# A change to a kernel

A Trainium2 kernel in raw Bass. Each change is traced through the code before it is run; then its result is given, and at the end why.

## The inputs

From the reference program:

~~~python
D_MODEL = 1024
BATCH = 1
SEQ = 512
DEPTH = 1
ATTN_HEADS = 8
ATTN_HEAD_DIM = 64
ATTN_WIDTH = ATTN_HEADS * ATTN_HEAD_DIM
IDX_HEADS = 8
IDX_DIM = 64
TOPK_MAX = 256
Q_BLOCK = 128
REL_BUCKETS = 32
REL_MAX_DISTANCE = 128
RWKV_HEADS = 8
RWKV_HEAD_DIM = 64
RWKV_WIDTH = RWKV_HEADS * RWKV_HEAD_DIM
DECAY_LORA = 64
AAA_LORA = 64
GATE_LORA = 160
FFN_HIDDEN = ((8 * D_MODEL + 3 * 256 - 1) // (3 * 256)) * 256
RMS_EPS = 1e-6
GN_EPS = 64e-5
ATTN_SPLITS = (ATTN_WIDTH, ATTN_WIDTH, ATTN_WIDTH, IDX_HEADS * IDX_DIM, IDX_DIM, IDX_HEADS)
RWKV_SPLITS = (RWKV_WIDTH, RWKV_WIDTH, RWKV_WIDTH, DECAY_LORA, AAA_LORA, GATE_LORA)
ATTN_IN = sum(ATTN_SPLITS)
RWKV_IN = sum(RWKV_SPLITS)
GATE_IN = 2 * D_MODEL
IN_WIDTH = ATTN_IN + RWKV_IN + GATE_IN
_first_inputs = first_inputs
_narrow_inputs = first_inputs
CHUNK = 64
D_RNN = 1280
RNN_HEADS = 20
RNN_HEAD_DIM = D_RNN // RNN_HEADS
CONV_WIDTH = 4
LRU_C = 8.0
D_SGU = 1024
SGU_GROUPS = 8
SGU_BLOCK = 128
N_BRANCH = 2
def setup_inputs(seed=0):
    out = dict(first_inputs(seed))
    for name, value in second_inputs(seed + 1).items():
        if name != "x":
            out[name + "_2"] = value
    for name, value in third_inputs(seed + 2).items():
        if name != "x":
            out[name + "_3"] = value
    return out
def setup_inputs(seed=0):
    import zlib
    import numpy as np
    out = dict(_drawn_inputs(seed))
    spreads = {}
    factors = {'norm_mix_g_2': 2.677,
     'lru_lambda_2': 82.104,
     'a_log_3': 2.977,
     'g_norm_mlp_3': 2.869,
     'conv_w_2': 26.448,
     'conv_b_2': 55.36,
     'lru_w_a_2': 29.344,
     'lru_b_a_2': 64.0,
     'lru_w_x_2': 25.672,
     'lru_b_x_2': 64.0,
     'w_branch_a_2': 8.0}
    for name, (base, spread) in spreads.items():
        noise = np.random.default_rng([zlib.crc32(name.encode()), seed]).standard_normal(out[name].shape)
        drawn = base * np.exp(spread * noise) if base else spread * noise
        out[name] = __import__('jax').numpy.asarray(drawn.astype(out[name].dtype))
    for name, factor in factors.items():
        out[name] = (out[name] * factor).astype(out[name].dtype)
    return out
~~~

## The kernel

This version passes the check below. Parts that the changes do not touch are left out, as marked.

~~~python
from contextlib import ExitStack
import numpy as np
import concourse.bass as bass
from concourse import mybir
F32 = mybir.dt.float32
F32R = mybir.dt.float32r
ALU = mybir.AluOpType
ACT = mybir.ActivationFunctionType
P = 128
T = 512
NT = T // P
D = 1024
DC = D // P
HD = 64
# ... lines 15 to 92 left out
    def up(self, sem):
        self.made[sem.name] = self.made.get(sem.name, 0) + 1
        return 1
    def own(self, sem):
        return self.made[sem.name]
    def next(self, sem, k=1):
        self.seen[sem.name] = self.seen.get(sem.name, 0) + k
        return self.seen[sem.name]
def program(nc, a, out):
    ctx = ExitStack()
    with ctx:
# ... lines 104 to 118 left out
        work = ctx.enter_context(nc.sbuf_tensor("work", [P, NW * T], F32))
        work_r = [nc.alloc_sbuf_tensor_at(f"work_r{g}", [P, min(GROUP, NW - g * GROUP) * T], F32R,
                                          offset=work_at + g * GROUP * T * 4) for g in range(-(-NW // GROUP))]
        bank = [ctx.enter_context(nc.psum_tensor(f"bank{i}", [P, T], F32)) for i in range(8)]
        sems = {}
        def S(name):
            if name not in sems:
                sems[name] = ctx.enter_context(nc.semaphore(name))
            return sems[name]
        psum_for = {"act": S("psum_for_act"), "dve": S("psum_for_dve"),
                    "act_beside": S("beside_for_act"), "dve_beside": S("beside_for_dve")}
        evac_by = {"act": S("evac_by_act"), "dve": S("evac_by_dve"),
                   "act_beside": S("beside_by_act"), "dve_beside": S("beside_by_dve")}
        landed = [S(f"slab_landed_{i}") for i in range(RING)]
        def W(i, n=1):
            if i >= NW:
                g, k = divmod(i - NW, DC)
                return (x_raw if g else xh_plain)[:, k:k + n, :].rearrange("p c t -> p (c t)")
            return work[:, i * T:(i + n) * T]
# ... lines 138 to 150 left out
        def V(name, i=0):
            at = VEC[name][0] + i
            return vec[:, at:at + 1]
# ... lines 154 to 161 left out
        pair = C("pair")
# ... lines 163 to 194 left out
        HIGH_2 = list(range(29, 29 + RC + 8))
# ... lines 196 to 205 left out
        entries = {
            "in_a": (32, "mix1", list(range(40, 48)), list(range(48, 56)), (56, 57, 58)),
            "up1_0": (0, "ffn1", list(range(32, 40)), [50, 51, 52, 53, 54, 55, 60, 61], (48, 49, 58)),
            "in_b": (0, "mix2", list(range(24, 32)), list(range(32, 40)), (40, 41, 42)),
            "up2_0": (0, "ffn2", list(range(37, 45)), [24, 25, 26, 27, 28, 45, 46, 47], (48, 49, 58)),
            "in_m": (0, None, list(range(40, 48)), list(range(48, 56)), (56, 57, 58)),
            "up3_0": (0, "ffn3", list(range(26, 34)), list(range(40, 48)), (48, 49, 50)),
            "end": (0, None, None, None, (48, 49, 50)),
        }
        TWICE = (59, 60, 61)
        IN_ATTENTION, IN_SEQUENCE, IN_MLSTM, IN_GLA, IN_LEVEL, IN_STATE = 4, 0, 6, 1, 0, 8
# ... lines 217 to 223 stand in the diff
        SHIFT_FROM = 16
        GLA_STEPS = [(h, half) for h in range(4) for half in (256, 128, 64, 32, 16, 8, 4, 2, 1, 0)]
        WEIGHTS = (32, 45)
        ROW, ROW_WORK = 58, 59
        VALUES = (60, 61, 16, 17)
        handed_at = {}
# ... lines 230 to 234 left out
        def _(pe):
            n = Count()
            handed = {"act": 0, "dve": 0, "act_beside": 0, "dve_beside": 0}
# ... lines 238 to 240 left out
            def hand(b, who):
                handed[who] += 1
                last[b] = (evac_by[who], handed[who])
                return 1
            def mark(stage):
                handed_at[stage] = dict(handed)
# ... lines 247 to 253 left out
            def dense(stage, n_slabs, kc, moving, whos, ready):
                handed_at[stage] = dict(handed)
# ... lines 256 to 259 left out
                def some(i, count, first):
                    for j in range(count):
# ... lines 262 to 266 left out
                        else:
                            pe.wait_ge(evac_by[who_of[j]], hand0[who_of[j]] + rank[j] + 1 +
# ... lines 269 to 286 left out
                for g in range(n_slabs):
                    w = who_of[g % RING]
                    handed[w] += 1
                    last[g % RING] = (evac_by[w], handed[w])
# ... lines 291 to 312 left out
            def merge(name, nb, high, low, n_tiles):
                layout = merge_slabs[name]
                mark(name)
# ... lines 316 to 360 left out
            def sum_tiles(tiles, b, who, lhsT, ready=None):
                if last[b]:
                    pe.wait_ge(*last[b])
                for k, t in enumerate(tiles):
                    if ready is not None:
                        pe.wait_ge(ready, n.next(ready))
                    ins = pe.matmul(bank[b][:, :], lhsT, t, start=(k == 0), stop=(k == len(tiles) - 1))
                ins.then_inc(psum_for[who], hand(b, who))
                return last[b]
# ... lines 370 to 516 left out
            steps = [(i, h) for i in range(NT) for h in range(8)]
            def logits(g):
                i, h = steps[g]
# ... lines 520 to 525 left out
            for p in range(A_ALONE, 32):
                if p == 31:
                    mark("attention")
# ... lines 529 to 532 left out
                if p in A_SUMS:
                    c = 2 * A_SUMS.index(p)
                    for e in range(2):
                        sum_tiles([W(48 + c + e)], 4 + e, "act", pair, S("qk_square"))
                if p in A_FLIPS:
                    if p == A_FLIPS[0]:
                        pe.wait_ge(S("table_back"), n.next(S("table_back"), 16))
                    c = 2 * A_FLIPS.index(p)
                    flips((c, c + 1))
                    if p == A_FLIPS[-1]:
                        mark("flipped")
                if p in A_VALUES:
                    if p == A_VALUES[0]:
                        pe.wait_ge(S("qk_normed"), n.next(S("qk_normed"), 8))
                    for e in range(2):
                        t = 2 * A_VALUES.index(p) + e
                        turn([(W(8 + c)[:, t * P:(t + 1) * P], c * P) for c in range(4)], 4 + e, "act")
                if p in A_SCORES:
                    if p == A_SCORES[0]:
                        pe.wait_ge(*last[A_TILES.index(31) % RING])
                        turn([(W(31)[:, t * P:(t + 1) * P], t * P) for t in range(NT)], 4, "dve")
                    g = 2 * A_SCORES.index(p)
                    for e in range(2):
                        index_score(1 + (g + e) // 8, (g + e) % 8)
            def turn_probs(g):
                i, h = steps[g]
                pe.wait_ge(S("probs_ready"), n.next(S("probs_ready")))
                turned[g] = turn([(W(57 + g % 2)[:, s * P:(s + 1) * P], s * P) for s in range(i + 1)], 6, "act")
            def values(g):
                i, h = steps[g]
                r = slice(HD * (h % 2), HD * (h % 2) + HD)
                pe.wait_ge(*turned[g])
                if last[7]:
                    pe.wait_ge(*last[7])
                for s in range(i + 1):
# ... lines 568 to 605 stand in the diff
            pe.wait_ge(S("operands_ready_2"), n.next(S("operands_ready_2")))
            ar = W(0, 8).rearrange("p (c n s t) -> p c n s t", c=4, n=NT, s=2)
            half = [slice(0, HD), slice(HD, P)]
            pairs = [(c, par) for c in range(4) for par in range(2)]
            cols = lambda c, par: slice((2 * c + par) * HD, (2 * c + par + 1) * HD)
            turned_at, inverse_at = {}, {}
            def masked_products(ch, heads):
# ... lines 613 to 621 left out
                if 7 in heads:
                    mark(f"products{ch}")
            def turn_operands(ch):
                cs = slice(ch * P, (ch + 1) * P)
                turned_at[ch] = [turn([(W(src + c)[:, cs], c * P) for c in range(4)], b, "act_beside")
# ... lines 627 to 645 left out
            def inverse_times(ch):
# ... lines 647 to 655 left out
                ins.then_inc(psum_for["act_beside"], hand(2, "act_beside"))
            def outputs(ch):
# ... lines 658 to 665 left out
                for c, par in pairs:
                    ins = pe.matmul(at(c, par), W(30)[:, cols(c, par)],
                                    W(PRODUCTS[ch % 2] + 2 * c + par)[:, 3 * P:4 * P], start=False, stop=(c == 3))
                    if c == 3:
                        ins.then_inc(psum_for["act_beside"], hand(par, "act_beside"))
# ... lines 671 to 698 left out
            mark("groupnorm")
            for c in range(4):
                if last[4 + c % 2]:
                    pe.wait_ge(*last[4 + c % 2])
                pe.matmul(bank[4 + c % 2][:, :], pair, W(58 + c), start=True, stop=True)\
                    .then_inc(psum_for["dve"], hand(4 + c % 2, "dve"))
            for c in range(4):
                sum_tiles([W(40 + c)], 6 + c % 2, "act", pair, S("y_square"))
# ... lines 707 to 734 left out
            pe.wait_ge(evac_by["act"], handed["act"])
# ... lines 736 to 1007 left out
        def _(act):
# ... lines 1009 to 1012 left out
            def high_part(s, i=0):
                slot = s % RING
                act.wait_ge(landed[slot], i * 16 + 16 * (s // RING + 1))
                act.copy(slab_high[:, slot, :], slab[:, slot, :]).then_inc(S("slab_high"), 1)
# ... lines 1017 to 1038 left out
            def send_gate():
# ... lines 1040 to 1046 left out
                act.copy(staging[:, s, :], bank[t % 4][:, :]).then_inc(S("gate_out"), 1)
# ... lines 1048 to 1059 left out
            def copy_tiles(stage, total, dst, fn=None):
                base = tiles(stage)
                def evacuate(i, b):
                    act.wait_ge(psum_for["act"], i * RING + (base + b + 1))
                    if fn is None:
                        act.copy(dyn(dst, i * RING + b), bank[b][:, :]).then_inc(evac, 1)
# ... lines 1066 to 1075 left out
            def x_tile(stage, c, sem, value):
# ... lines 1077 to 1088 left out
                if high:
                    act.wait_ge(S("raw_gained"), n.next(S("raw_gained")))
                    act.copy(WR(high[c]), W(low[c])).then_inc(S("raw_high"), n.up(S("raw_high")))
# ... lines 1092 to 1098 left out
            def norm(stage):
# ... lines 1100 to 1118 left out
                if entries[stage][2]:
                    for c in range(DC):
                        act.wait_ge(S("xn_raw"), n.next(S("xn_raw")))
                        act.copy(xh[:, c, :], x_raw[:, c, :]).then_inc(S("xn_high"), n.up(S("xn_high")))
                        if c in (3, 7):
                            high_next()
            def relu_up(stage, k):
                if stage in entries:
                    for t in range(RING):
                        act.wait_ge(evac_by["dve"], handed_at[f"{stage}_entry"]["dve"] + t + 1)
# ... lines 1129 to 1141 left out
            def silu_up(stage, k):
                if stage in entries:
                    for q in range(2):
                        act.wait_ge(evac_by["dve"], handed_at[f"{stage}_entry"]["dve"] + 2 * q + 1)
# ... lines 1146 to 1177 left out
            eps[1e-6], eps[64e-6], eps[64e-5], eps["one"], eps["kk"] = SM(300), SM(301), SM(302), SM(303), SM(304)
            def x_high(c):
                _, _, high, low, _ = entries["in_a"]
                act.wait_ge(S("raw_gained"), n.next(S("raw_gained")))
                act.copy(WR(high[c]), W(low[c])).then_inc(S("raw_high"), n.up(S("raw_high")))
# ... lines 1183 to 1202 left out
            act.wait_ge(evac_by["dve"], handed_at["in_a_entry"]["dve"] + RING)
            def bias_table():
                for o, b, w in ((W(57), 6, T), (W(58), 7, P)):
                    act.wait_ge(psum_for["act"], n.next(psum_for["act"]))
                    act.copy(o[0:8, 0:w], bank[b][0:8, 0:w]).then_inc(evac, n.up(evac))
# ... lines 1208 to 1216 left out
            for p in range(A_ALONE, 32):
                high_next()
                act.wait_ge(psum_for["act"], n.next(psum_for["act"]))
                act.copy(W(A_TILES[p]), bank[p % RING][:, :]).then_inc(evac, n.up(evac))
# ... lines 1221 to 1229 left out
                if p in A_SUMS:
                    c = 2 * A_SUMS.index(p)
                    for e in range(2):
                        bias, scale = (eps[6.4e-05], 1.0) if c < 4 else (eps[1e-06], 1.0 / HD)
                        act.wait_ge(psum_for["act"], n.next(psum_for["act"]))
                        act.activation(W(48 + c + e), bank[4 + e][:, :], ACT.Ln, bias=bias, scale=scale)\
# ... lines 1236 to 1241 left out
                if p in A_FLIPS:
                    for e in range(2):
                        act.wait_ge(psum_for["act"], n.next(psum_for["act"]))
                        act.copy(W(40 + 2 * A_FLIPS.index(p) + e), bank[6 + e][:, :]).then_inc(evac, n.up(evac))
                if p in A_VALUES:
                    if p == A_VALUES[0]:
                        act.wait_ge(S("qk_normed"), n.next(S("qk_normed"), 8))
                    for e in range(2):
                        act.wait_ge(psum_for["act"], n.next(psum_for["act"]))
                        act.copy(W(48 + 2 * A_VALUES.index(p) + e), bank[4 + e][:, :]).then_inc(evac, n.up(evac))
                if p in A_SCORES:
                    for e in range(2):
                        index_relu(2 * A_SCORES.index(p) + e)
            steps = [(i, h) for i in range(NT) for h in range(8)]
            act.wait_ge(S("relu_used"), n.next(S("relu_used"), 2))
            def exps(g):
                i, h = steps[g]
                b = g % 2
                act.wait_ge(S("logits_ready"), n.next(S("logits_ready")))
                act.activation(W(57 + b)[:, 0:(i + 1) * P], W(57 + b)[:, 0:(i + 1) * P], ACT.Exp, bias=SM(200 + b),
# ... lines 1262 to 1264 left out
            def turned(g):
                i, h = steps[g]
                act.wait_ge(psum_for["act"], n.next(psum_for["act"]))
                act.copy(W(59 + g % 2)[:, 0:(i + 1) * P], bank[6][:, 0:(i + 1) * P]).then_inc(evac, n.up(evac))
                act.wait_ge(evac, n.own(evac))
            def valued(g):
                i, h = steps[g]
                r = slice(HD * (h % 2), HD * (h % 2) + HD)
                act.wait_ge(psum_for["act"], n.next(psum_for["act"]))
                act.copy(W(32 + h // 2)[r, i * P:(i + 1) * P], bank[7][r, 0:P]).then_inc(evac, n.up(evac))
            def key_squares():
                for c in range(4):
# ... lines 1277 to 1317 stand in the diff
                act.activation(SM(4 * c, 4), w3(44 + c)[:, :, 63], ACT.Exp, scale=-EXPM05).then_inc(chain, n.up(chain))
                act.wait_ge(chain, n.own(chain))
                act.activation(W(40 + c), W(40 + c), ACT.Exp, scale=-EXPM05)\
                    .then_inc(S("decays_ready"), n.up(S("decays_ready")))
                act.activation(W(44 + c), W(48 + c), ACT.Exp, scale=-EXPM05)\
                    .then_inc(S("decays_ready"), n.up(S("decays_ready")))
                act.wait_ge(S("decays_ready"), n.own(S("decays_ready")))
# ... lines 1325 to 1330 stand in the diff
                    act.copy(o[0:HD], at[0:HD, :, 0:HD]).then_inc(S("blocks_packed"), n.up(S("blocks_packed")))
                    act.copy(o[HD:P], at[HD:P, :, HD:P]).then_inc(S("blocks_packed"), n.up(S("blocks_packed")))
            two = lambda hf: slice(hf * 256, (hf + 1) * 256)
            def start_copies(x, first):
                for hf in range(2):
                    act.wait_ge(psum_for["act"], n.next(psum_for["act"]))
                    act.copy(W(x)[:, two(hf)], bank[first + hf][:, 0:256]).then_inc(evac, n.up(evac))
            def level_copies(lv, tt):
                r = slice(HD if lv == 6 else 0, P)
                for hf in range(2):
                    act.wait_ge(psum_for["act"], n.next(psum_for["act"]))
                    act.copy(W(tt)[r, two(hf)], bank[4 + hf][r, 0:256]).then_inc(evac, n.up(evac))
            def whole_copies(xT, whole):
                for r in (slice(0, HD), slice(HD, P)):
# ... lines 1345 to 1351 stand in the diff
                pack_blocks([W3(PRODUCTS[ch % 2], 8)[:, :, 0:P]], PACKED[ch % 2], 8)
                start_copies(LEVEL_X[ch % 2], 6)
            def inverse_times():
                act.wait_ge(for_beside, n.next(for_beside))
                act.mul(W(56), bank[2][:, :], -1.0).then_inc(by_beside, n.up(by_beside))
            def outputs(ch):
                for par in range(2):
                    r = slice(HD * par, HD * par + HD)
                    act.wait_ge(for_beside, n.next(for_beside))
                    act.copy(yv[r, :, ch * P:(ch + 1) * P], bank[par][r, :].rearrange("p (c t) -> p c t", c=4))\
                        .then_inc(by_beside, n.up(by_beside))
            def branch_highs(tiles_, high, low):
                for c in tiles_:
                    act.copy(WR(high[c]), W(low + c)).then_inc(S("branch_high"), n.up(S("branch_high")))
# ... lines 1366 to 1372 left out
            for ch in range(NT):
# ... lines 1374 to 1383 left out
                for dst, b in ((28, 0), (29, 1), (30, 2)):
                    act.wait_ge(for_beside, n.next(for_beside))
                    act.copy(W(dst), bank[b][:, :]).then_inc(by_beside, n.up(by_beside))
# ... lines 1387 to 1391 left out
            act.wait_ge(by_beside, n.own(by_beside))
            gates_back(1, 8, a["x"])
            for c in range(4):
                act.wait_ge(evac_by["dve"], handed_at["groupnorm"]["dve"] + c + 1)
                act.activation(W(40 + c), W(58 + c), ACT.Square).then_inc(S("y_square"), n.up(S("y_square")))
            for c in range(4):
                act.wait_ge(psum_for["act"], n.next(psum_for["act"]))
                act.activation(W(44 + c), bank[6 + c % 2][:, :], ACT.Ln, bias=eps[0.00064], scale=1.0 / HD)\
# ... lines 1400 to 1404 left out
            def merge(name, block_no, sg, high, low, n_branch, x_from, merged):
# ... lines 1406 to 1410 left out
                elif block_no == 2:
# ... lines 1412 to 1416 left out
                for j in range(DC):
# ... lines 1418 to 1420 left out
                    if j + 1 < DC:
                        if j:
                            act.wait_ge(evac_by["dve"], handed_at[name]["dve"] + nb * j)
# ... lines 1424 to 1426 left out
                    act.activation(W(sg + nb * (j % 2), nb), W(sg + nb * (j % 2), nb), ACT.Sigmoid)\
                        .then_inc(S("sigmoids_ready"), n.up(S("sigmoids_ready")))
                    if j:
                        act.wait_ge(S("merged_ready"), n.next(S("merged_ready")))
                        act.copy(xh[:, j - 1, :], W(merged + j - 1))\
                            .then_inc(S("merged_high"), n.up(S("merged_high")))
                act.wait_ge(S("merged_ready"), n.next(S("merged_ready")))
                act.copy(xh[:, DC - 1, :], W(merged + DC - 1))\
# ... lines 1435 to 1437 left out
            for q in range(2):
                act.wait_ge(evac_by["dve"], handed_at["in_b_entry"]["dve"] + 2 * q + 2)
# ... lines 1440 to 1455 left out
            for c in range(RC):
                act.wait_ge(psum_for["act"], n.next(psum_for["act"]))
                act.activation(W(31 + c), bank[4][:, :], ACT.Sigmoid, bias=V("ba", c)).then_inc(evac, n.up(evac))
                act.wait_ge(psum_for["act"], n.next(psum_for["act"]))
                act.activation(W(c), bank[5][:, :], ACT.Sigmoid, bias=V("bx", c)).then_inc(evac, n.up(evac))
            act.wait_ge(evac, n.own(evac))
            act.wait_ge(S("softplus_ready"), n.next(S("softplus_ready")))
            for c in range(RC):
                act.activation(W(41 + c), W(31 + c), ACT.Tanh, scale=SM(20 + c)).then_inc(chain, n.up(chain))
# ... lines 1465 to 1496 left out
            act.activation(W(45), bank[5][:, :], ACT.Ln, bias=eps[1e-06], scale=1.0 / D).then_inc(evac, n.up(evac))
# ... lines 1498 to 1501 left out
            for t in range(NT):
                for hf in range(2):
                    act.wait_ge(psum_for["act"], n.next(psum_for["act"]))
                    act.copy(W(37 + 2 * t + hf), bank[6 + hf][:, :]).then_inc(evac, n.up(evac))
# ... lines 1506 to 1517 left out
            for t in range(18 - RING):
# ... lines 1519 to 1522 left out
                act.copy(W(12 + t if t < 6 else t - 6), bank[t % RING][:, :]).then_inc(evac, 1)
# ... lines 1524 to 1526 left out
            act.wait_ge(evac_by["dve"], handed_at["in_m_entry"]["dve"] + RING)
            act.activation(W(18)[0:4, :], W(16)[0:4, :], ACT.Identity, bias=V("bi")[0:4]).then_inc(chain, n.up(chain))
            act.activation(W(19)[0:4, :], W(17)[0:4, :], ACT.Identity, bias=V("bf")[0:4]).then_inc(chain, n.up(chain))
# ... lines 1530 to 1537 left out
            for c in range(4):
                act.activation(W(12 + c), W(12 + c), ACT.Sigmoid).then_inc(chain, n.up(chain))
            act.wait_ge(psum_for["act"], n.next(psum_for["act"]))
            act.copy(SM(100, 16), bank[4][:, 0:16]).then_inc(evac, n.up(evac))
            act.wait_ge(evac, n.own(evac))
            for t in range(NT):
                act.wait_ge(psum_for["act"], n.next(psum_for["act"]))
                act.copy(W(25 + t), bank[4 + t % 2][:, :]).then_inc(evac, n.up(evac))
# ... lines 1546 to 1556 left out
            def floor_copy(h):
                act.wait_ge(psum_for["act"], n.next(psum_for["act"]))
                act.copy(W(FLOOR[h % 2]), bank[6][:, :]).then_inc(evac, n.up(evac))
                act.wait_ge(evac, n.own(evac))
            def rates():
                act.activation(W(17)[32:36, :], W(17)[32:36, :], ACT.Sigmoid)\
                    .then_inc(S("beta_ready"), n.up(S("beta_ready")))
                act.wait_ge(S("beta_ready"), n.own(S("beta_ready")))
            def decays():
# ... lines 1566 to 1572 left out
                act.activation(SM(60)[32:36], V("alog")[32:36], ACT.Exp).then_inc(chain, n.up(chain))
# ... lines 1574 to 1612 left out
            act.activation(W(18, 4), W(18, 4), ACT.Ln, bias=eps["one"]).then_inc(S("lf_parts"), n.up(S("lf_parts")))
# ... lines 1614 to 1616 left out
            for t in range(NT):
                act.wait_ge(psum_for["act"], n.next(psum_for["act"]))
                act.copy(W(22 + t), bank[6 + t % 2][:, :]).then_inc(evac, n.up(evac))
# ... lines 1620 to 1625 left out
            def head_square(h):
                act.wait_ge(psum_for["act"], n.next(psum_for["act"]))
                act.copy(W(37 + h), bank[7][:, :]).then_inc(evac, n.up(evac))
# ... lines 1629 to 1650 left out
            act.activation(W(37, 4), W(37, 4), ACT.Ln, bias=eps[1e-06], scale=1.0 / P).then_inc(chain, n.up(chain))
# ... lines 1652 to 1663 left out
            for c in range(8):
                act.wait_ge(psum_for["act"], n.next(psum_for["act"]))
                act.activation(W(c), bank[4 + c % 2][:, :], ACT.Ln, bias=eps[1e-06]).then_inc(evac, n.up(evac))
# ... lines 1667 to 1670 left out
            for t in range(16 - FIRST_D):
# ... lines 1672 to 1674 left out
                act.copy(W(FIRST_D + t), bank[t % RING][:, :]).then_inc(evac, 1)
# ... lines 1676 to 1687 left out
            for t in range(NT):
                act.wait_ge(psum_for["act"], n.next(psum_for["act"]))
                act.copy(W(VALUES[t]), bank[4 + t % 2][:, :]).then_inc(evac, n.up(evac))
            early[1] = (32 + EARLY_M + EARLY_L) * DC + sum(IN_GDN)
            send_gates(0, early[1] // DC)
            for t in range(NT):
                act.wait_ge(psum_for["act"], n.next(psum_for["act"]))
                act.copy(W(18 + t), bank[4 + t % 2][:, :]).then_inc(evac, n.up(evac))
# ... lines 1696 to 1707 left out
            for ch in range(NT):
                act.wait_ge(psum_for["act"], n.next(psum_for["act"]))
                act.copy(W(40), bank[5][:, :]).then_inc(evac, n.up(evac))
# ... lines 1711 to 1731 left out
        def _(dve):
# ... lines 1733 to 1832 left out
            def split_hidden(p, h0, i, per, b, first=0):
# ... lines 1834 to 1838 left out
                dve.tensor_tensor(low, raw, plain(high), ALU.subtract).then_inc(S("hidden_split"), 1)
# ... lines 1840 to 1858 left out
            def squared_up(stage, p, k):
# ... lines 1860 to 1864 left out
                a0, h0 = handed_at[stage]["act"], hidden[0]
                low = W3(hidden_at(p)[1], 8)
                s0 = n.made.get(S("hidden_square").name, 0)
                with dve.Fori(0, k // RING) as i:
                    for b in range(RING):
                        dve.wait_ge(evac_by["act"], i * RING + (a0 + b + 1))
# ... lines 1871 to 1876 left out
            def gated_up(stage, p, k):
# ... lines 1878 to 1882 left out
                a0, h0, base = handed_at[stage]["act"], hidden[0], handed_at[stage]["dve"]
                low = W3(hidden_at(p)[1], 8)
                with dve.Fori(0, k // 2) as i:
                    for q in range(2):
                        dve.wait_ge(evac_by["act"], i * 2 + (a0 + q + 1))
# ... lines 1888 to 1906 left out
            def merge(name, nb, sg, out_at, tmp):
# ... lines 1908 to 1912 left out
                for j in range(DC):
                    dve.wait_ge(S("sigmoids_ready"), n.next(S("sigmoids_ready")))
                    for g in range(nb):
                        first = name == "w_merge1"
                        dve.wait_ge(psum_for["dve"], base + (MERGE_1.index((j, g)) if first else nb * j + g) + 1)
# ... lines 1918 to 1961 left out
            for p in range(DC // 2):
# ... lines 1963 to 1967 left out
                for c in (2 * p, 2 * p + 1):
                    dve.wait_ge(S("raw_high"), n.next(S("raw_high")))
                    dve.tensor_tensor(WR(low[c]), W(low[c]), plain(WR(high[c])), ALU.subtract)\
# ... lines 1971 to 1978 left out
            for c in range(8):
                dve.wait_ge(S("qk_rstd"), n.next(S("qk_rstd")))
                dve.scalar_tensor_tensor(W(c), W(c), V("qg" if c < 4 else "kg"), W(48 + c), ALU.mult, ALU.mult)\
# ... lines 1982 to 1988 left out
            def add_score(i, h):
                w = (i + 1) * P
                sc = work[:, mask_at[i]:mask_at[i] + w]
                dve.wait_ge(evac_by["act"], scored[8 * (i - 1) + h])
# ... lines 1993 to 2022 left out
            steps = [(i, h) for i in range(NT) for h in range(8)]
            def add_max(g):
                i, h = steps[g]
# ... lines 2026 to 2035 left out
            def scale_probs(g):
                i, h = steps[g]
# ... lines 2038 to 2044 left out
            for g in range(len(steps)):
                if g + 1 < len(steps):
                    add_max(g + 1)
                scale_probs(g)
                if picked[NT - 1] < PICKS:
                    top_k(NT - 1, 1)
                k = g - SHIFT_FROM
                if 0 <= k < len(shift_tiles):
                    t = shift_tiles[k]
# ... lines 2054 to 2075 stand in the diff
                    .then_inc(chain, n.up(chain))
                dve.wait_ge(chain, n.own(chain))
                dve.tensor_tensor(W(20 + c), W(20 + c), W(57 + c % 2), ALU.mult).then_inc(chain, n.up(chain))
                dve.tensor_tensor(W(52 + c), W(KEYS + c), W(52 + c), ALU.mult).then_inc(chain, n.up(chain))
# ... lines 2080 to 2091 stand in the diff
            ar = W(0, 8).rearrange("p (c n s t) -> p c n s t", c=4, n=NT, s=2)
            for c in range(4):
                dve.wait_ge(S("decays_ready"), n.next(S("decays_ready"), 3))
                dve.tensor_tensor(ar[:, c, :, 0, :], w3(KEYS + c), w3(40 + c), ALU.mult).then_inc(chain, n.up(chain))
                dve.tensor_tensor(ar[:, c, :, 1, :], w3(16 + c), w3(44 + c), ALU.mult).then_inc(chain, n.up(chain))
            dve.tensor_tensor(SM(20, 12).rearrange("p (c n) -> p c n", c=4), c4(44)[:, :, 0:3, 127], SM(0,
# ... lines 2098 to 2107 left out
            two = lambda name: C(name, 0, 2 * P).unsqueeze(1).broadcast_to([P, 2, 2 * P])
            s3 = W(31)[:, 0:4 * HD].rearrange("p (c v) -> p c v", c=4)
            eight = lambda i: W(i, 2).rearrange("p (h t) -> p h t", h=8)
            for_beside, by_beside = psum_for["dve_beside"], evac_by["dve_beside"]
            def masked_products(ch, heads):
                for h in heads:
                    dve.wait_ge(for_beside, n.next(for_beside))
                    dve.tensor_tensor(W(PRODUCTS[ch % 2] + h).rearrange("p (a b) -> p a b", a=2), bank[h % 4][:,
                        :].rearrange("p (a b) -> p a b", a=2), two("strict"), ALU.mult)\
                        .then_inc(by_beside, n.up(by_beside))
            def start_chunk(ch):
                dve.wait_ge(by_beside, n.own(by_beside))
                inverse_start([W3(PRODUCTS[ch % 2], 8)[:, :, 0:P]], LEVEL_X[ch % 2] + 1, 8)
            def right_side():
                r4 = W(57).rearrange("p (c s v) -> p c s v", c=4, s=2)
                for par in range(2):
                    dve.wait_ge(for_beside, n.next(for_beside))
                    dve.tensor_copy(r4[:, :, par, :], bank[par][:, 0:4 * HD].rearrange("p (c v) -> p c v", c=4))\
                        .then_inc(by_beside, n.up(by_beside))
            def state(ch):
                dve.wait_ge(for_beside, n.next(for_beside))
                u3 = bank[3][:, 0:4 * HD].rearrange("p (c v) -> p c v", c=4)
                gg = SM(20, 12).rearrange("p (c n) -> p c n", c=4)[:, :, ch:ch + 1].broadcast_to([P, 4, HD])
                if ch == 0:
                    dve.tensor_copy(s3, u3).then_inc(by_beside, n.up(by_beside))
                else:
                    dve.tensor_tensor(s3, s3, u3, ALU.add).then_inc(by_beside, n.up(by_beside))
                dve.wait_ge(by_beside, n.own(by_beside))
# ... lines 2136 to 2161 left out
            for c in range(4):
                dve.wait_ge(S("y_rstd"), n.next(S("y_rstd")))
                dve.scalar_tensor_tensor(W(58 + c), W(58 + c), V("lnw", c), W(44 + c), ALU.mult, ALU.mult)\
                    .then_inc(chain, n.up(chain))
                dve.wait_ge(chain, n.own(chain))
                dve.scalar_tensor_tensor(W(58 + c), W(58 + c), V("lnb", c), W(16 + c), ALU.add, ALU.add)\
# ... lines 2168 to 2183 left out
            for c in range(RC):
# ... lines 2185 to 2188 left out
                dve.tensor_scalar(W(21 + c), xr[:, c, 0:T], V("convw", c), V("convb", c), ALU.mult, ALU.add)\
                    .then_inc(chain, n.up(chain))
                dve.wait_ge(chain, n.own(chain))
                for k in range(1, 4):
                    sig = S("conv_done") if (c, k) == (RC - 1, 3) else chain
                    dve.scalar_tensor_tensor(W(21 + c), xr[:, c, k:k + T], V("convw", k * RC + c), W(21 + c),
# ... lines 2195 to 2229 left out
            for c in range(RC):
                dve.wait_ge(evac_by["act"], handed_at["lru"]["act"] + 2 * c + 2)
# ... lines 2232 to 2254 left out
            for c in range(8):
# ... lines 2256 to 2259 left out
                dve.tensor_scalar(W(29 + c), W(29 + c), V("lnb2", c), None, ALU.add).then_inc(sig, n.up(sig))
# ... lines 2261 to 2297 left out
            dve.wait_ge(evac_by["act"], handed_at["c_turned"]["act"])
# ... lines 2299 to 2323 left out
            for h in range(4):
# ... lines 2325 to 2329 left out
                dve.wait_ge(evac_by["act"], handed_at[f"floor{h}"]["act"] + 1)
# ... lines 2331 to 2385 left out
            def collect(i):
                h, half = GLA_STEPS[i]
                w0, b = WEIGHTS[h % 2], 4 + i % 2
# ... lines 2389 to 2423 left out
            for c in range(12):
                dve.wait_ge(evac_by["act"], handed_at["in_d"]["act"] + c + 1)
                dve.tensor_scalar(W(18 + c), W(c), V("conv3", 36 + c), None, ALU.mult).then_inc(chain, n.up(chain))
# ... lines 2427 to 2502 left out
            for ch in range(NT):
                if ch:
                    dve.wait_ge(psum_for["dve"], n.next(psum_for["dve"]))
                    dve.tensor_tensor(W(39), W(VALUES[ch]), bank[4][:, :], ALU.subtract).then_inc(evac, n.up(evac))
# ... lines 2507 to 2536 left out
        def _(pool):
# ... lines 2538 to 2592 left out
            pool.wait_ge(evac_by["act"], handed_at["flipped"]["act"])
            steps = [(i, h) for i in range(NT) for h in range(8)]
            def biases(g):
# ... lines 2596 to 2601 left out
                if g >= 2:
                    pool.wait_ge(evac_by["dve"], handed_at["attention"]["dve"] + g - 1)
# ... lines 2604 to 2607 left out
            pool.wait_ge(evac_by["act"], handed_at["attention"]["act"])
            for i, name, rows in zip(LOW_RANK, ("w2a2", "g2a", "g2b"), (P, P, 32)):
                pool.dma_start(W(i)[0:rows, :], a[name]).then_inc(S("lora_loads"), 16)
            for g in range(len(steps)):
# ... lines 2612 to 2614 left out
                if 0 <= k < len(shift_tiles):
                    if k >= 2:
                        pool.wait_ge(S("shift_done"), n.next(S("shift_done")))
# ... lines 2618 to 2691 left out
def arrays_of(i):
# ... lines 2693 to 2754 left out
    W_ = 512
    m0, l0 = 0, 4 * W_ + 8
    d0 = l0 + 4 * W_ + 16
    g0 = d0 + 4 * W_ + 8
# ... lines 2759 to 2790 left out
~~~

## The check

Each version is built for the chip and then run in the instruction-level simulator with its race detector on. The run must end, and the outputs must be finite and agree with the reference within bounds. A version can fail by a data race, a semaphore race, a deadlock, NaN or inf, wrong values, a read of memory that it has not written, or a refusal by the build. The simulator fills memory that was never written with NaN and refuses most reads of bytes that still belong to an earlier tile.

## Change 1, to the kernel above

~~~diff
--- before.py
+++ after.py
@@ -217,7 +217,9 @@
         AFTER_ATTENTION = 16
         KEYS, SQUARES, RK, LOW_RANK = 8, 4, 0, (12, 13, 14)
         IN_SGU, UV_AHEAD = 3, 2
-        shift_tiles = list(range(16, 30)) + [31]
+        shift_tiles = [28] + list(range(20, 24)) + list(range(16, 20)) + list(range(24, 28)) + [29, 31]
+        KEYS_FROM, HIDDEN_AT, RATES_AT = 21, 20, (30, 31)
+        RATE_BANKS, KEY_BANKS = (0, 4, 0, 4), (6, 7, 2, 3)
         A_TILES = list(range(16)) + [30, 31] + list(range(16, 30))
         A_ALONE, A_SUMS, A_FLIPS, A_VALUES, A_SCORES = 8, range(9, 13), range(13, 17), (15, 16), range(18, 30)
         PICKS, PICKS_ALONE = TOPK // 8, 4
@@ -568,38 +570,40 @@
                     ins = pe.matmul(bank[7][r, 0:P], W(48 + s)[:, h * HD:(h + 1) * HD],
                                     W(59 + g % 2)[:, s * P:(s + 1) * P], start=(s == 0), stop=(s == i))
                 ins.then_inc(psum_for["act"], hand(7, "act"))
+            def rates(c):
+                s = slice(c * P, (c + 1) * P)
+                for e in range(2):
+                    b, r = RATE_BANKS[c] + e, slice(e * HD, (e + 1) * HD)
+                    if last[b]:
+                        pe.wait_ge(*last[b])
+                    pe.matmul(bank[b][:, :], W(LOW_RANK[0])[r, s], W(28)[r, :], start=True, stop=True)\
+                        .then_inc(psum_for["act_beside"], hand(b, "act_beside"))
             for g in range(len(steps) + 1):
                 if g + 1 < len(steps):
                     logits(g + 1)
                 if g < len(steps):
                     early_gates(IN_ATTENTION)
+                    if g in RATES_AT:
+                        if g == RATES_AT[0]:
+                            pe.wait_ge(S("lora_ready"), n.next(S("lora_ready")))
+                            pe.wait_ge(S("lora_loads"), n.next(S("lora_loads"), 48))
+                        rates(RATES_AT.index(g))
                     turn_probs(g)
                 if g >= 1:
                     values(g - 1)
-            mark("rwkv")
-            def low_rank(c):
-                s = slice(c * P, (c + 1) * P)
-                wa, g0, g1 = (W(i) for i in LOW_RANK)
-                if last[4]:
-                    pe.wait_ge(*last[4])
-                pe.matmul(bank[4][:, :], wa[0:HD, s], W(28)[0:HD, :], start=True, stop=True)\
-                    .then_inc(psum_for["act"], hand(4, "act"))
-                if last[5]:
-                    pe.wait_ge(*last[5])
-                pe.matmul(bank[5][:, :], wa[HD:P, s], W(28)[HD:P, :], start=True, stop=True)\
-                    .then_inc(psum_for["act"], hand(5, "act"))
-                if last[6]:
-                    pe.wait_ge(*last[6])
-                pe.matmul(bank[6][:, :], g0[:, s], W(29), start=True, stop=False)
-                pe.matmul(bank[6][:, :], g1[0:32, s], W(31)[0:32, :], start=False, stop=True)\
-                    .then_inc(psum_for["act"], hand(6, "act"))
             mark("key_sums")
             for c in range(4):
-                sum_tiles([W(SQUARES + c)], 4 + c, "dve", pair, S("kk_square"))
-            pe.wait_ge(S("lora_ready"), n.next(S("lora_ready"), 3))
-            pe.wait_ge(S("lora_loads"), n.next(S("lora_loads"), 48))
+                sum_tiles([W(SQUARES + c)], KEY_BANKS[c], "dve", pair, S("kk_square"))
+            for c in (2, 3):
+                rates(c)
+            pe.wait_ge(S("lora_ready"), n.next(S("lora_ready"), 2))
             for c in range(4):
-                low_rank(c)
+                s = slice(c * P, (c + 1) * P)
+                if last[c]:
+                    pe.wait_ge(*last[c])
+                pe.matmul(bank[c][:, :], W(LOW_RANK[1])[:, s], W(29), start=True, stop=False)
+                pe.matmul(bank[c][:, :], W(LOW_RANK[2])[0:32, s], W(31)[0:32, :], start=False, stop=True)\
+                    .then_inc(psum_for["act"], hand(c, "act"))
             for c in range(4):
                 sum_tiles([W(RK + c)], 4 + c, "dve", pair, S("rk_ready"))
             pe.wait_ge(S("operands_ready"), n.next(S("operands_ready")))
@@ -1277,41 +1281,43 @@
                     act.wait_ge(S("kk_raw"), n.next(S("kk_raw")))
                     act.activation(W(SQUARES + c), W(KEYS + c), ACT.Square)\
                         .then_inc(S("kk_square"), n.up(S("kk_square")))
-            def hidden_layers():
-                act.wait_ge(S("shift_done"), n.next(S("shift_done"), 15))
-                act.activation(W(28)[0:HD, :], W(28)[0:HD, :], ACT.Tanh).then_inc(S("lora_ready"), n.up(S("lora_ready")))
-                act.activation(W(29), W(29), ACT.Sigmoid).then_inc(S("lora_ready"), n.up(S("lora_ready")))
-                act.activation(W(31)[0:32, :], W(31)[0:32, :], ACT.Sigmoid)\
-                    .then_inc(S("lora_ready"), n.up(S("lora_ready")))
+            for_beside, by_beside = psum_for["act_beside"], evac_by["act_beside"]
+            def rates(c):
+                for e, o, bias in ((0, 40, "w0"), (1, 52, "a0")):
+                    act.wait_ge(for_beside, n.next(for_beside))
+                    act.activation(W(o + c), bank[RATE_BANKS[c] + e][:, :], ACT.Sigmoid, bias=V(bias, c))\
+                        .then_inc(by_beside, n.up(by_beside))
             for g in range(len(steps) + 2):
                 if g < len(steps):
                     exps(g)
-                elif g == len(steps):
-                    key_squares()
+                if g == HIDDEN_AT:
+                    act.wait_ge(S("shift_done"), n.next(S("shift_done")))
+                    act.activation(W(28)[0:HD, :], W(28)[0:HD, :], ACT.Tanh)\
+                        .then_inc(S("lora_ready"), n.up(S("lora_ready")))
+                if g == len(steps):
+                    rates(0)
                 if 1 <= g <= len(steps):
                     turned(g - 1)
+                if g == len(steps):
+                    key_squares()
                 if g >= 2:
                     valued(g - 2)
                 if g == len(steps):
-                    hidden_layers()
+                    rates(1)
                 send_gates(IN_ATTENTION if g < len(steps) else 0)
             send_gates(0, AFTER_ATTENTION)
-            def low_rank(c):
-                act.wait_ge(psum_for["act"], n.next(psum_for["act"]))
-                act.activation(W(40 + c), bank[4][:, :], ACT.Sigmoid, bias=V("w0", c)).then_inc(evac, n.up(evac))
-                act.wait_ge(psum_for["act"], n.next(psum_for["act"]))
-                act.activation(W(52 + c), bank[5][:, :], ACT.Sigmoid, bias=V("a0", c)).then_inc(evac, n.up(evac))
-                act.wait_ge(psum_for["act"], n.next(psum_for["act"]))
-                act.copy(W(36 + c), bank[6][:, :]).then_inc(evac, n.up(evac))
+            for c in (2, 3):
+                rates(c)
+            act.wait_ge(S("shift_done"), n.next(S("shift_done"), 14))
+            act.activation(W(29), W(29), ACT.Sigmoid).then_inc(S("lora_ready"), n.up(S("lora_ready")))
+            act.activation(W(31)[0:32, :], W(31)[0:32, :], ACT.Sigmoid).then_inc(S("lora_ready"), n.up(S("lora_ready")))
             for c in range(4):
                 act.wait_ge(evac_by["dve"], handed_at["key_sums"]["dve"] + c + 1)
                 act.activation(W(SQUARES + c), W(SQUARES + c), ACT.Ln).then_inc(chain, n.up(chain))
-                act.wait_ge(chain, n.own(chain))
+            act.wait_ge(chain, n.own(chain))
             for c in range(4):
                 act.activation(W(SQUARES + c), W(SQUARES + c), ACT.Exp, bias=eps["kk"], scale=-0.5)\
                     .then_inc(S("kk_rstd"), n.up(S("kk_rstd")))
-            for c in range(4):
-                low_rank(c)
             w3 = lambda i: W(i).rearrange("p (n t) -> p n t", n=NT)
             for c in range(4):
                 act.wait_ge(S("decay_sums"), n.next(S("decay_sums")))
@@ -1325,6 +1331,9 @@
                 act.activation(W(48 + c), W(48 + c), ACT.Exp, scale=EXPM05)\
                     .then_inc(S("decays_ready"), n.up(S("decays_ready")))
             act.wait_ge(S("decays_ready"), n.own(S("decays_ready")))
+            for c in range(4):
+                act.wait_ge(psum_for["act"], n.next(psum_for["act"]))
+                act.copy(W(36 + c), bank[c][:, :]).then_inc(evac, n.up(evac))
             def pack_blocks(sources, packed, heads):
                 for k, at in enumerate(sources):
                     o = W(packed).rearrange("p (h t) -> p h t", t=HD)[:, k * heads:(k + 1) * heads, :]
@@ -1345,7 +1354,6 @@
                     act.copy(whole[r, :, r], W(xT).rearrange("p (h t) -> p h t", t=HD)[r])\
                         .then_inc(S("inverse_whole"), n.up(S("inverse_whole")))
             eight = lambda i: W(i, 2).rearrange("p (h t) -> p h t", h=8)
-            for_beside, by_beside = psum_for["act_beside"], evac_by["act_beside"]
             yv = W(58, 4).rearrange("p (c t) -> p c t", c=4)
             def start_chunk(ch):
                 act.wait_ge(evac_by["dve_beside"], handed_at[f"products{ch}"]["dve_beside"])
@@ -2054,22 +2062,37 @@
                     dve.wait_ge(S("shift_diff"), n.next(S("shift_diff")))
                     dve.scalar_tensor_tensor(W(t), W(38 + k % 2), V("mu", t - 16), W(t), ALU.mult, ALU.add)\
                         .then_inc(S("shift_done"), n.up(S("shift_done")))
-            for c in range(4):
-                dve.tensor_scalar(W(KEYS + c), W(20 + c), V("kk", c), None, ALU.mult)\
-                    .then_inc(S("kk_raw"), n.up(S("kk_raw")))
+                c = g - KEYS_FROM
+                if 0 <= c < 4:
+                    dve.wait_ge(S("shift_done"), shift_tiles.index(20 + c) + 1)
+                    dve.tensor_scalar(W(KEYS + c), W(20 + c), V("kk", c), None, ALU.mult)\
+                        .then_inc(S("kk_raw"), n.up(S("kk_raw")))
             dve.tensor_scalar(SM(40, 4), vec[:, VEC["ka"][0]:VEC["ka"][0] + 4], -1.0, 1.0, ALU.mult, ALU.add)\
                 .then_inc(chain, n.up(chain))
             dve.wait_ge(chain, n.own(chain))
-            for c in range(4):
-                dve.wait_ge(psum_for["dve"], n.next(psum_for["dve"]))
-                dve.tensor_scalar(W(SQUARES + c), bank[4 + c][:, :], 1e-24, 2.0 ** 30, ALU.max, ALU.mult)\
-                    .then_inc(evac, n.up(evac))
-            for c in range(4):
-                dve.wait_ge(evac_by["act"], handed_at["rwkv"]["act"] + 3 * c + 2)
+            w3 = lambda i: W(i).rearrange("p (n t) -> p n t", n=NT)
+            def decay_sums(c):
+                dve.wait_ge(evac_by["act_beside"], 2 * c + 1)
                 for t in range(NT):
                     cs = slice(t * P, (t + 1) * P)
                     dve.tensor_tensor_scan(W(44 + c)[:, cs], ones, W(40 + c)[:, cs], 0.0, ALU.mult, ALU.add)\
                         .then_inc(chain, n.up(chain))
+                dve.wait_ge(chain, n.own(chain))
+                dve.tensor_tensor(w3(48 + c), w3(44 + c), w3(44 + c)[:, :, 63:64].broadcast_to([P, NT, P]), ALU.subtract)\
+                    .then_inc(chain, n.up(chain))
+                dve.wait_ge(chain, n.own(chain))
+                dve.tensor_tensor(W(40 + c), W(48 + c), W(40 + c), ALU.subtract)\
+                    .then_inc(S("decay_sums"), n.up(S("decay_sums")))
+            for c in range(2):
+                decay_sums(c)
+            for c in range(4):
+                dve.wait_ge(psum_for["dve"], n.next(psum_for["dve"]))
+                dve.tensor_scalar(W(SQUARES + c), bank[KEY_BANKS[c]][:, :], 1e-24, 2.0 ** 30, ALU.max, ALU.mult)\
+                    .then_inc(evac, n.up(evac))
+            for c in range(2, 4):
+                decay_sums(c)
+            for c in range(4):
+                dve.wait_ge(evac_by["act_beside"], 2 * c + 2)
                 dve.wait_ge(S("kk_rstd"), n.next(S("kk_rstd")))
                 dve.tensor_tensor(W(KEYS + c), W(KEYS + c), W(SQUARES + c), ALU.mult).then_inc(chain, n.up(chain))
                 dve.tensor_scalar(W(57 + c % 2), W(52 + c), V("ka", c), SM(40 + c), ALU.mult, ALU.add)\
@@ -2080,12 +2103,6 @@
                 dve.wait_ge(chain, n.own(chain))
                 dve.scalar_tensor_tensor(W(RK + c), W(16 + c), V("rk", c), W(20 + c), ALU.mult, ALU.mult)\
                     .then_inc(S("rk_ready"), n.up(S("rk_ready")))
-                w3 = lambda i: W(i).rearrange("p (n t) -> p n t", n=NT)
-                dve.tensor_tensor(w3(48 + c), w3(44 + c), w3(44 + c)[:, :, 63:64].broadcast_to([P, NT, P]), ALU.subtract)\
-                    .then_inc(chain, n.up(chain))
-                dve.wait_ge(chain, n.own(chain))
-                dve.tensor_tensor(W(40 + c), W(48 + c), W(40 + c), ALU.subtract)\
-                    .then_inc(S("decay_sums"), n.up(S("decay_sums")))
             c4 = lambda i: W(i, 4).rearrange("p (c n t) -> p c n t", c=4, n=NT)
             dve.wait_ge(S("rk_ready"), n.own(S("rk_ready")))
             dve.wait_ge(psum_for["dve"], n.next(psum_for["dve"], 4))
~~~

### Trace

1. The hunks, in order.
 - Constants: `shift_tiles` becomes 28, 20..23, 16..19, 24..27, 29, 31. New are `KEYS_FROM`=21, `HIDDEN_AT`=20, `RATES_AT`=(30,31), `RATE_BANKS`=(0,4,0,4), `KEY_BANKS`=(6,7,2,3).
 - PE: `rates(c)` goes to banks b, b+1 on `act_beside`, for c=0,1 inside the step loop at g=30,31 and c=2,3 after the key sums. Key sums move to banks 6,7,2,3, the gate products to banks 0..3. `mark("rwkv")` goes.
 - ACT: the tanh on W(28) at g=20; `rates(0)` and `rates(1)` at g=32, `rates(2)`, `rates(3)` after the loop; the two sigmoids, the Ln/Exp pairs and the W(36+c) copies are reordered.
 - ACT: the later definition of `for_beside` is removed.
 - DVE: the `KEYS` products move into steps 21..24. `decay_sums(c)` writes W(44+c), W(48+c), W(40+c), with c=0,1 before the key-square evacuations and 2,3 after them.
 - DVE: the old W(48+c)/W(40+c) subtractions leave the `rk_ready` loop.

2. Shift order. With k=g-16, tile 28 comes at g=16, 20..23 at g=17..20, 16..19 at g=21..24, 31 at g=30: 15 tiles, as before. `V("mu", t - 16)` goes by tile. Tile 20+c has index 1+c, so `wait_ge(S("shift_done"), shift_tiles.index(20 + c) + 1)` is 2 at g=21 and 5 at g=24, all made by g=20. No self-wait arises.

3. Are W(8..11) free at g=21? Their printed readers are the value turns, `turn([(W(8 + c)[:, t * P...` at p=15,16. PE issued those before any logits, and the Trainium skill states that matmuls complete in program order. DVE at step 21 has consumed logits products from later PE work. The early write of `KEYS` is therefore ordered.

4. Tanh on W(28). ACT waits for `shift_done` 1 at g=20, which is tile 28. The raising DVE instruction waited for pool's `shift_diff`, so pool's read of W(28) is finished. `lora_ready` is 1 after the tanh, 2 and 3 after the sigmoids; PE waits for 1 at g=30 and for 1+2=3 later. ACT's second shift wait is 1+14=15. Rows 64..127 of W(28) come through the same chain. These counts agree.

5. `rates` on PE. For c=0 the banks are 0 and 1, each behind `if last[b]: pe.wait_ge(*last[b])`. The body of `early_gates` is left out; 4 units per step over 32 steps against `AFTER_ATTENTION`=16 fits a gate tile every two steps, tile 15 in bank 3. The operands, `W(LOW_RANK[0])[r, s]` and `W(28)[r, :]`, have matching rows and are the same as in the removed `low_rank`. The two row halves go to different banks. Nothing illegal shows.

6. Can the loop lock up? ACT at g=32 runs `rates(0)`, `turned(31)`, `key_squares`, `valued(30)`, `rates(1)`; at g=33 `valued(31)`. PE issues rates 0 before `turn_probs(30)` and rates 1 before `turn_probs(31)`, then values(30), values(31). ACT needs nothing from PE that waits on a later ACT line. `kk_raw` is made by DVE steps 21..24. On the printed lines no cycle forms.

7. `act_beside` counts. `handed` starts at 0, and rates raise it by 2 per c, so `2 * c + 1` is 1,3,5,7 and `2 * c + 2` is 2,4,6,8, if no left-out line uses that pair earlier. ACT calls `n.up(by_beside)`, so its later `n.own` follows.

8. W(40+c) and W(52+c) written by ACT at g=32. W(40..47) hold the flipped table, which pool's left-out `biases` presumably reads. `exps(31)` waited for `logits_ready` of step 31, which follows DVE's `add_max(31)`. The lines that would tie pool's read in are left out, so no fault is claimed.

9. `decay_sums(0)` on DVE. The removed code wrote W(48+c) only after `dve.wait_ge(psum_for["dve"], n.next(psum_for["dve"]))` for the four key sums, which PE issued after values(31). Which wait stands ahead of it now? After the step loop come the SM(40,4) line with its `chain` wait, then `dve.wait_ge(evac_by["act_beside"], 2 * c + 1)`, that is 1. After the scans comes `dve.tensor_tensor(w3(48 + c), ...`: W(48) is overwritten.

10. Who still reads W(48)? ACT's `W(48 + 2 * A_VALUES.index(p) + e)` fills W(48..51) with the turned values, and PE's `values(g)` takes `W(48 + s)[:, h * HD:(h + 1) * HD]` for s in 0..i. Steps 30 and 31 have i=3, h=6 and 7, so they read W(48) through W(51), in columns 384..447 and 448..511. The DVE write covers all 512 columns of W(48).

11. Is values(31) finished when `act_beside` reaches 1? That increment comes from the first activation of `rates(0)` at ACT g=32, which precedes `turned(31)` on ACT. PE's `values(31)` begins with `pe.wait_ge(*turned[g])`, which is met only by the later `turned(31)` copy. The awaited increment is therefore made before values(31) may even start. Two other DVE conditions could help: the last `scale_probs(31)` also precedes `turn_probs(31)`, and `chain` is DVE's own. Neither covers the read.

12. The second trip: `decay_sums(1)` waits for 3, raised by `rates(1)` after `valued(30)`. That covers values(30), but values(31) is consumed by `valued(31)` at g=33, later still. W(49) has the same open pair. For c=2,3 the key sums evacuated between follow values(31) on PE, so W(50) and W(51) are safe.

13. Remaining places. Key sums wait for `last[6]` (turned 31) and `last[7]` (valued 31); banks 2 and 3 rest on their `last` entries. ACT's Ln waits for `key_sums` + c + 1 and all Ln's finish at `chain` before the Exps. The gate products in banks 0..3 wait for `last[c]`, the evacuation of rates 2 or of a key sum; the W(36+c) copies follow in order. No further fault shows.

14. Weighing. The unordered pair is DVE's write of W(48) (and W(49)) against PE's read in values(31). It is there on every schedule, since no semaphore path leads from values(31) to the write; a detector going by ordering reports it even if the scans delay the write. Wrong attention values would be a consequence, reported later. The forecast is a data race in SBUF.

Verdict before the run: it fails with a data race (chance of passing: 5 in 100).

### Result

The version failed with a data race.

~~~text
RaceCondition: Single-core race (core 0)
WRITE(work) without proper synchronization with prior op READ(work) which is PE instruction #1404, but this WRITE is only synchronized with PE instructions through #1385.
Prior Instruction I-1797 :  PE Matmult wait:S[evac_by_act]>=136 out=[dt.float32@bank7_set:[[512, 64], [1, 128]]] in=[dt.float32@work_set+30208:[[31744, 128], [1, 128]], dt.float32@work_set+24960:[[31744, 128], [1, 64]]] start_tensor_calc=True stop_tensor_calc=False tile_size=(128, 64) tile_position=(0, 0) 
Current Instruction I-20186 : DVE TensorTensor wait:S[dve_chain]>=142 out=[dt.float32@work_set+24576:[[31744, 128], [1, 512]]] in=[dt.float32@work_set+22528:[[31744, 128], [1, 512]], dt.float32@work_set+22591:[[31744, 128], [128, 4], [0, 128]]] op=AluOpType.subtract  update:S[dve_chain]++1
~~~

## Trying a fix

Steps 9 to 11 found it: offset 24576 is W(48), written by the first subtraction of `decay_sums(0)`, and PE #1404 reads 24960, columns 384..447, with W(59), so it belongs to values(30); values(31) is as open. The W(48+c) writes must follow the key sums again; the W(44+c) scans may stay early.

~~~diff
--- before.py
+++ after.py
@@ -2072,5 +2072,5 @@
             dve.wait_ge(chain, n.own(chain))
             w3 = lambda i: W(i).rearrange("p (n t) -> p n t", n=NT)
-            def decay_sums(c):
+            def decay_scans(c):
                 dve.wait_ge(evac_by["act_beside"], 2 * c + 1)
                 for t in range(NT):
@@ -2078,4 +2078,5 @@
                     dve.tensor_tensor_scan(W(44 + c)[:, cs], ones, W(40 + c)[:, cs], 0.0, ALU.mult, ALU.add)\
                         .then_inc(chain, n.up(chain))
+            def decay_sums(c):
                 dve.wait_ge(chain, n.own(chain))
                 dve.tensor_tensor(w3(48 + c), w3(44 + c), w3(44 + c)[:, :, 63:64].broadcast_to([P, NT, P]), ALU.subtract)\
@@ -2085,10 +2086,13 @@
                     .then_inc(S("decay_sums"), n.up(S("decay_sums")))
             for c in range(2):
-                decay_sums(c)
+                decay_scans(c)
             for c in range(4):
                 dve.wait_ge(psum_for["dve"], n.next(psum_for["dve"]))
                 dve.tensor_scalar(W(SQUARES + c), bank[KEY_BANKS[c]][:, :], 1e-24, 2.0 ** 30, ALU.max, ALU.mult)\
                     .then_inc(evac, n.up(evac))
+            for c in range(2):
+                decay_sums(c)
             for c in range(2, 4):
+                decay_scans(c)
                 decay_sums(c)
             for c in range(4):
~~~

All four key-sum waits now precede every write of W(48) to W(51), and PE issues those sums after values(31), so values(30) and values(31) are both covered. The scans write only W(44+c), and the `chain` wait still precedes each subtraction. Counts are unchanged, and the key sums need nothing from the moved subtractions, so no cycle is added. The remaining risk is a later fault that the first one hid, in the reordered banks or in left-out readers. Chance of passing: 77 in 100.

The patched version passed the check.

The run confirms that moving the subtractions for c=0,1 behind the key-sum evacuations clears the race, and the check found no second fault; the patched version was not run on a chip. It cures the fault and keeps the early scans, giving up only the early subtractions for c=0,1. "The W(48+c) writes must follow the key sums again" is too strong: a DVE wait that covers ACT's `valued(31)` copy would order them too.

## Why change 1 failed

The rule is that a write needs a semaphore path from every earlier read of its bytes on another engine, and a wait that can be met before that read has finished gives none. Before the change the first `psum_for["dve"]` wait of the key sums gave that path: PE issued those sums after `values(31)`, and by the Trainium skill matmuls complete in program order. One such wait is enough for both value products.

On a chip nothing orders the pair either, since the engines synchronise only through semaphores; whether the scans' delay would hide it is not run.

The trace in hindsight. The forecast was right. Steps 9 to 11 decided it, and they hold. Step 11 names `values(31)`, while the message reports `values(30)`, which step 10 also lists as a reader; both are unordered for c=0. Step 12's W(49) pair was not reported, as the run stopped at W(48); in the patched version that write also comes after the key-sum evacuations. Steps 7 and 8 rested partly on left-out lines; the patched version keeps those counts and writes, and the check found no fault there.

To carry over. When a write is moved ahead of a semaphore wait, list every earlier reader of those bytes that this wait covered, and check that the waits still ahead of the write can only be met after each of those reads has finished.
